# Retuning the feed-forward split: fewer half-width blocks, more blocks in the combined-product phase, and a new background budget with a full drain

A Trainium2 kernel in Tile, reviewed for correctness before it was run.

## The reference

~~~python
import math
import jax, jax.numpy as jnp
from jax import lax
import numpy as np
D_MODEL = 1024
BATCH = 1
SEQ = 512
DEPTH = 1
DEC_BATCH = 8
DEC_SEQ = 8
PAST_LEN = 4096
PAGE_SIZE = 128
D_CONV = D_MODEL
CONV_A_W = 3
D_RNN = D_MODEL
CONV_B_W = 4
N_BLK = 16
BLK = D_RNN // N_BLK
LRU_C = 8.0
N_MEM = 256
MEM_HEADS = 4
MEM_HEAD_DIM = D_MODEL // MEM_HEADS
D_FF = int(math.ceil(8 * D_MODEL / 3 / 256) * 256)
N_NORMS = 7
EPS = 1e-6
D_IN = 3 * D_CONV + D_RNN + 2 * D_MODEL
kernel_name = "hybrid_conv_rglru_xattn_decoder_step"
def rms_norm(x, g):
    xf = x.astype(jnp.float32)
    y = xf * lax.rsqrt(jnp.mean(xf * xf, axis=-1, keepdims=True) + EPS)
    return (y * g.astype(jnp.float32)).astype(x.dtype)
def causal_dwconv(x, buf, w):
    width = w.shape[0]
    t = x.shape[1]
    xp = jnp.concatenate([buf.astype(x.dtype), x], axis=1)
    y = xp[:, 0:t] * w[0]
    for k in range(1, width):
        y = y + xp[:, k:k + t] * w[k]
    return y, xp[:, t:]
def rg_lru(u, h0, w_a, b_a, w_x, b_x, lam):
    bsz, t, c = u.shape
    ub = u.reshape(bsz, t, N_BLK, BLK)
    r = jax.nn.sigmoid(jnp.einsum('btnk,nkj->btnj', ub, w_a).reshape(bsz, t, c) + b_a)
    i = jax.nn.sigmoid(jnp.einsum('btnk,nkj->btnj', ub, w_x).reshape(bsz, t, c) + b_x)
    log_a = -LRU_C * r.astype(jnp.float32) * jax.nn.softplus(-lam.astype(jnp.float32))
    a = jnp.exp(log_a)
    mult = jnp.sqrt(-jnp.expm1(2.0 * log_a))
    b = mult * (i * u).astype(jnp.float32)
    b = b.at[:, 0].add(a[:, 0] * h0.astype(jnp.float32))
    def combine(c1, c2):
        a1, b1 = c1
        a2, b2 = c2
        return a1 * a2, a2 * b1 + b2
    _, h = lax.associative_scan(combine, (a, b), axis=1)
    return h.astype(u.dtype), h[:, -1]
def mem_kv(mem, g_mem, w_kv):
    m = rms_norm(mem, g_mem)
    kv = (m @ w_kv).reshape(mem.shape[0], N_MEM, 2, MEM_HEADS, MEM_HEAD_DIM)
    return kv[:, :, 0], kv[:, :, 1]
def cross_attend(xn, mk, mv, w_q, w_o):
    bsz, t, _ = xn.shape
    q = (xn @ w_q).reshape(bsz, t, MEM_HEADS, MEM_HEAD_DIM)
    s = jnp.einsum('bthd,bmhd->bhtm', q.astype(jnp.float32), mk.astype(jnp.float32)) * (MEM_HEAD_DIM ** -0.5)
    p = jax.nn.softmax(s, axis=-1).astype(xn.dtype)
    o = jnp.einsum('bhtm,bmhd->bthd', p, mv.astype(xn.dtype)).reshape(bsz, t, D_MODEL)
    return o @ w_o
def layer(x, mk, mv, buf_a, buf_b, h0, lw):
    (g, w_in, conv_a_w, w_conv_out, conv_b_w, conv_b_b, w_gate_a, b_gate_a, w_gate_x, b_gate_x,
     lru_lambda, w_rnn_out, w_mix_out, w_q_x, w_o_x, w_ffn_in, w_ffn_out) = lw
    xn = rms_norm(x, g[0])
    proj = xn @ w_in
    cuts = [D_CONV, 2 * D_CONV, 3 * D_CONV, 3 * D_CONV + D_RNN, 3 * D_CONV + D_RNN + D_MODEL]
    hb, hc, hh, u, gc, gr = jnp.split(proj, cuts, axis=-1)
    ya, new_a = causal_dwconv(hc * hh, buf_a, conv_a_w)
    y_conv = (hb * ya) @ w_conv_out
    uc, new_b = causal_dwconv(u, buf_b, conv_b_w)
    uc = uc + conv_b_b
    hseq, h_last = rg_lru(uc, h0, w_gate_a, b_gate_a, w_gate_x, b_gate_x, lru_lambda)
    y_rnn = hseq @ w_rnn_out
    z = jax.nn.sigmoid(gc) * y_conv + jax.nn.sigmoid(gr) * y_rnn
    x = x + rms_norm(z @ w_mix_out, g[1])
    x = x + rms_norm(cross_attend(rms_norm(x, g[2]), mk, mv, w_q_x, w_o_x), g[3])
    xn = rms_norm(x, g[4])
    gate, up = jnp.split(xn @ w_ffn_in, 2, axis=-1)
    x = x + rms_norm((jax.nn.silu(gate) * up) @ w_ffn_out, g[5])
    return x, new_a, new_b, h_last
def setup_inputs(seed: int = 0) -> dict:
    key = jax.random.key(seed)
    ks = jax.random.split(key, 32)
    f32 = jnp.float32
    nrm = lambda k, shape, s: (jax.random.normal(k, shape, f32) * s)
    a_init = jax.random.uniform(ks[20], (DEPTH, D_RNN), f32, 0.9, 0.999)
    return {
        "x_prompt": nrm(ks[0], (BATCH, SEQ, D_MODEL), 1.0),
        "x_sample": nrm(ks[1], (DEC_BATCH, DEC_SEQ, D_MODEL), 1.0),
        "state_conv_a": nrm(ks[2], (DEPTH, DEC_BATCH, CONV_A_W - 1, D_CONV), 1.0),
        "state_conv_b": nrm(ks[3], (DEPTH, DEC_BATCH, CONV_B_W - 1, D_RNN), 1.0),
        "state_rglru": nrm(ks[4], (DEPTH, DEC_BATCH, D_RNN), 0.5),
        "cache_mem_k": nrm(ks[5], (DEPTH, DEC_BATCH, N_MEM, MEM_HEADS, MEM_HEAD_DIM), 1.0),
        "cache_mem_v": nrm(ks[6], (DEPTH, DEC_BATCH, N_MEM, MEM_HEADS, MEM_HEAD_DIM), 1.0),
        "mem_prompt": nrm(ks[7], (BATCH, N_MEM, D_MODEL), 1.0),
        "norm_gains": 1.0 + nrm(ks[8], (DEPTH, N_NORMS, D_MODEL), 0.05),
        "w_in": nrm(ks[9], (DEPTH, D_MODEL, D_IN), D_MODEL ** -0.5),
        "conv_a_w": nrm(ks[10], (DEPTH, CONV_A_W, D_CONV), CONV_A_W ** -0.5),
        "w_conv_out": nrm(ks[11], (DEPTH, D_CONV, D_MODEL), D_CONV ** -0.5),
        "conv_b_w": nrm(ks[12], (DEPTH, CONV_B_W, D_RNN), CONV_B_W ** -0.5),
        "conv_b_b": nrm(ks[13], (DEPTH, D_RNN), 0.01),
        "w_gate_a": nrm(ks[14], (DEPTH, N_BLK, BLK, BLK), BLK ** -0.5),
        "b_gate_a": nrm(ks[15], (DEPTH, D_RNN), 0.01),
        "w_gate_x": nrm(ks[16], (DEPTH, N_BLK, BLK, BLK), BLK ** -0.5),
        "b_gate_x": nrm(ks[17], (DEPTH, D_RNN), 0.01),
        "lru_lambda": jnp.log(a_init) - jnp.log1p(-a_init),
        "w_rnn_out": nrm(ks[18], (DEPTH, D_RNN, D_MODEL), D_RNN ** -0.5),
        "w_mix_out": nrm(ks[19], (DEPTH, D_MODEL, D_MODEL), D_MODEL ** -0.5),
        "w_kv_x": nrm(ks[21], (DEPTH, D_MODEL, 2 * D_MODEL), D_MODEL ** -0.5),
        "w_q_x": nrm(ks[22], (DEPTH, D_MODEL, D_MODEL), D_MODEL ** -0.5),
        "w_o_x": nrm(ks[23], (DEPTH, D_MODEL, D_MODEL), D_MODEL ** -0.5),
        "w_ffn_in": nrm(ks[24], (DEPTH, D_MODEL, 2 * D_FF), D_MODEL ** -0.5),
        "w_ffn_out": nrm(ks[25], (DEPTH, D_FF, D_MODEL), D_FF ** -0.5),
    }
def reference(x_prompt, x_sample, state_conv_a, state_conv_b, state_rglru, cache_mem_k, cache_mem_v,
              mem_prompt, norm_gains, w_in, conv_a_w, w_conv_out, conv_b_w, conv_b_b, w_gate_a, b_gate_a,
              w_gate_x, b_gate_x, lru_lambda, w_rnn_out, w_mix_out, w_kv_x, w_q_x, w_o_x, w_ffn_in, w_ffn_out):
    xp, xs = x_prompt, x_sample
    bsz = xp.shape[0]
    zero_a = jnp.zeros((bsz, CONV_A_W - 1, D_CONV), xp.dtype)
    zero_b = jnp.zeros((bsz, CONV_B_W - 1, D_RNN), xp.dtype)
    zero_h = jnp.zeros((bsz, D_RNN), jnp.float32)
    pa, pb, ph, pk, pv, sa, sb, sh = [], [], [], [], [], [], [], []
    for l in range(DEPTH):
        lw = (norm_gains[l], w_in[l], conv_a_w[l], w_conv_out[l], conv_b_w[l], conv_b_b[l], w_gate_a[l],
              b_gate_a[l], w_gate_x[l], b_gate_x[l], lru_lambda[l], w_rnn_out[l], w_mix_out[l], w_q_x[l],
              w_o_x[l], w_ffn_in[l], w_ffn_out[l])
        mk, mv = mem_kv(mem_prompt, norm_gains[l, 6], w_kv_x[l])
        xp, na, nb, nh = layer(xp, mk, mv, zero_a, zero_b, zero_h, lw)
        pa.append(na); pb.append(nb); ph.append(nh); pk.append(mk); pv.append(mv)
        xs, ma, mb, mh = layer(xs, cache_mem_k[l], cache_mem_v[l], state_conv_a[l], state_conv_b[l],
                               state_rglru[l], lw)
        sa.append(ma); sb.append(mb); sh.append(mh)
    return (xp, xs, jnp.stack(pa), jnp.stack(pb), jnp.stack(ph), jnp.stack(pk), jnp.stack(pv),
            jnp.stack(sa), jnp.stack(sb), jnp.stack(sh))
_drawn_inputs = setup_inputs
def setup_inputs(seed=0):
    import zlib
    import numpy as np
    out = dict(_drawn_inputs(seed))
    spreads = {}
    factors = {'b_gate_a': 21.73, 'b_gate_x': 8.0}
    for name, (base, spread) in spreads.items():
        noise = np.random.default_rng([zlib.crc32(name.encode()), seed]).standard_normal(out[name].shape)
        drawn = base * np.exp(spread * noise) if base else spread * noise
        out[name] = __import__('jax').numpy.asarray(drawn.astype(out[name].dtype))
    for name, factor in factors.items():
        out[name] = (out[name] * factor).astype(out[name].dtype)
    return out
~~~

## The kernel before

This version passed the check below.

Parts that the change does not touch are left out, as marked.

~~~python
from collections import deque
from contextlib import ExitStack
import concourse.bass as bass
import concourse.tile as tile
from concourse import mybir
from concourse._compat import with_exitstack
from concourse.masks import make_identity
F32 = mybir.dt.float32
F32R = mybir.dt.float32r
AF = mybir.ActivationFunctionType
ALU = mybir.AluOpType
AX = mybir.AxisListType
D = 1024
KT = 8
TS = 64
TP = 512
T = TS + TP
HN = T // 2
DFF = 2816
KF = DFF // 128
EPS = 1e-6
HS = (0, 320)
HW = (320, 256)
NB = 7
ORDER = (
    "k0 k1 z0 k2 g0 qA0 v0 qA4 g2 k3 qA2 g1 g3 qA5 qA6 qA1 qA3 K0 v1 qB1 qA7 K1 qB0 S0 qB3 S1 v2 K2 D0 "
    "qB4 P0 v3 qB2 qB5 sB0 V0 sB2 V1 sB1 tB0 S2 K3 S3 sA3 tB1 qB6 K4 tB2 P1 D0 sA1 D0 qB7 V2 pB2 sB3 K5 "
    "S4 V3 S5 tA3 pB0 tA1 pB1 tB3 sA2 O2 XA0 pB3 O0 D0 sA0 P2 O3 K6 V4 K7 oB0 S6 D0 V5 S7 tA2 O1 tA0 oB1 "
    "P3 pA2 oB2 pA1 O5 V6 O4 V7 pA3 XB0 pA0 O6 O7 Z0 oB3 oA0 oA1 oA2 oA3 F0 F1 F2 F3 F4 F5 F6")
BUD = {"mix": 390, "kv": 306, "q": 480, "o": 2214, "F": 390, "s": 696}
UNIT = 640
NUNITS = 59
FIRST = 0
LU = 603
NU = 600
LA = 594
NA = 592
@with_exitstack
def decoder_step(
    ctx: ExitStack,
    tc: tile.TileContext,
    x_prompt, x_sample, state_conv_a, state_conv_b, state_rglru, cache_mem_k, cache_mem_v,
    mem_prompt, norm_gains, w_in, conv_a_w, w_conv_out, conv_b_w, conv_b_b, w_gate_a, b_gate_a,
    w_gate_x, b_gate_x, lru_lambda, w_rnn_out, w_mix_out, w_kv_x, w_q_x, w_o_x, w_ffn_in, w_ffn_out,
    y_prompt, y_sample, p_conv_a, p_conv_b, p_rglru, p_mem_k, p_mem_v, s_conv_a, s_conv_b, s_rglru,
):
    nc = tc.nc
    PE, ACT, DVE, POOL = nc.tensor, nc.scalar, nc.vector, nc.gpsimd
    cst = ctx.enter_context(tc.tile_pool(name="cst", bufs=1))
    upool = ctx.enter_context(tc.tile_pool(name="units", bufs=1))
    wraw_p = ctx.enter_context(tc.tile_pool(name="wraw", bufs=5))
    whi_p = ctx.enter_context(tc.tile_pool(name="whi", bufs=4))
    wlo_p = ctx.enter_context(tc.tile_pool(name="wlo", bufs=4))
    mm_p = ctx.enter_context(tc.tile_pool(name="mm", bufs=2, space=bass.MemoryType.PSUM))
    aux_p = ctx.enter_context(tc.tile_pool(name="aux", bufs=4, space=bass.MemoryType.PSUM))
    free_units = deque(range(NUNITS))
    owner = {}
    def new(dt=F32, n=1):
        if n > 1:
            return [new(dt) for _ in range(n)]
        i = free_units.popleft()
        t = upool.tile([128, UNIT], dt, tag=f"u{i}", name=f"u{i}")
        owner[id(t)] = (i, t)
        return t
    def free(*ts):
        for t in ts:
            if isinstance(t, (list, tuple)):
                free(*t)
            else:
                i, _ = owner.pop(id(t))
                free_units.append(i)
    def mmt():
        return mm_p.tile([128, 2, 512], F32, tag="mm", name="mm")
    def auxt():
        return aux_p.tile([128, 512], F32, tag="aux", name="aux")
    def f(ap):
        return ap.bitcast(F32)
    def split(hi, lo, src):
        ACT.copy(hi, src)
        DVE.tensor_sub(lo, src, f(hi))
    def mm3(out, wh, wl, xh, xl, start, stop):
        PE.matmul(out, lhsT=wh, rhs=xh, start=start, stop=False)
        PE.matmul(out, lhsT=wh, rhs=xl, start=False, stop=False)
        PE.matmul(out, lhsT=wl, rhs=xh, start=False, stop=stop)
    def hs(h):
        return slice(HS[h], HS[h] + HW[h])
    def w2(h, j):
        return slice(j * HW[h], (j + 1) * HW[h])
    def full(xh, xl):
        return lambda k, h: (xh[k][:, h * HN:(h + 1) * HN], xl[k][:, h * HN:(h + 1) * HN])
    def fullh(xh, xl):
        return lambda k, h: (xh[k][:, hs(h)], xl[k][:, hs(h)])
    def packed(xs):
        return lambda k, h: (xs[k][h][:, w2(h, 0)], xs[k][h][:, w2(h, 1)])
    def paired(xh, xl):
        return lambda k, h: (xh[k // 2][h][:, w2(h, k % 2)], xl[k // 2][h][:, w2(h, k % 2)])
    def gemm(out, W, X, h, k0=0, nk=KT, first=True, last=True):
        wh, wl = W
        for k in range(nk):
            xh, xl = X(k0 + k, h)
            mm3(out, wh[:, k, :], wl[:, k, :], xh, xl, first and k == 0, last and k == nk - 1)
    def gemm2(ps, W, X):
        for h in range(2):
            gemm(ps[:, h, :HN], W, X, h)
    def both(ap):
        return ap[:, 0:T].rearrange("p (h n) -> p h n", h=2)
    def pair(ap, h):
        return ap[:, 0:2 * HW[h]].rearrange("p (j n) -> p j n", j=2)
    def evac3(fn, ps, dst_s, dst_p, n0=HN):
        fn(dst_s, ps[:, 0, 0:TS].rearrange("p (b t) -> p b t", t=8), 0, TS)
        fn(dst_p[:, 0:n0 - TS], ps[:, 0, TS:n0], TS, n0)
        fn(dst_p[:, n0 - TS:TP], ps[:, 1, 0:T - n0], n0, T)
    wsrc = []
    class Halves:
        def __init__(self, units, k0=0):
            self.units, self.k0 = units, k0
        def __getitem__(self, at):
            k = at[1]
            if isinstance(k, slice):
                return Halves(self.units, self.k0 + k.start)
            k += self.k0
            return self.units[k // 4][:, (k % 4) * 128:(k % 4 + 1) * 128]
    def w_cols(w, r0, nk, c0, ncol, as_is=False, keep=False):
        src = w[r0:r0 + nk * 128, c0:c0 + ncol].rearrange("(k p) c -> p k c", p=128)
        wsrc.append(([src], nk, ncol, "keep" if keep else as_is))
        return len(wsrc) - 1
    def w_blocks(srcs):
        wsrc.append((srcs, 4 * len(srcs), 128, False))
        return len(wsrc) - 1
    raw, ready = {}, {}
    ptr = {"dma": 0, "prep": 0}
    def w_dma(upto):
        while ptr["dma"] <= min(upto, len(wsrc) - 1):
            i = ptr["dma"]
            srcs, nk, ncol, _ = wsrc[i]
            t = wraw_p.tile([128, 1024], F32, tag="wraw", name="wraw")
            n = nk * ncol // len(srcs)
            for j, src in enumerate(srcs):
                dst = t[:, j * n:(j + 1) * n].rearrange("p (k c) -> p k c", c=ncol)
                src = src if isinstance(src, list) else [src]
                nc.sync.dma_start(out=dst, in_=src[0])
                for more in src[1:]:
                    nc.gpsimd.dma_start(out=dst, in_=more, accum_op=ALU.add)
            raw[i] = t
            ptr["dma"] += 1
    parts = {}
    def w_part(i, b, dma_ahead=2):
        if i >= len(wsrc) or (b == 0 and ptr["prep"] > i) or (b == 1 and i not in parts):
            return
        assert b or ptr["prep"] == i
        w_dma(i + dma_ahead)
        _, nk, ncol, as_is = wsrc[i]
        if as_is or nk * ncol < 1024:
            if b == 0:
                w_prep(i)
            return
        if b == 0:
            ptr["prep"] += 1
            t = raw.pop(i)
            hi = whi_p.tile([128, 1024], F32R, tag="whi", name="whi")
            lo = wlo_p.tile([128, 1024], F32R, tag="wlo", name="wlo")
            parts[i] = t, hi, lo
            ready[i] = hi.rearrange("p (k c) -> p k c", c=ncol), lo.rearrange("p (k c) -> p k c", c=ncol)
        t, hi, lo = parts[i] if b == 0 else parts.pop(i)
        s = slice(b * 512, b * 512 + 512)
        split(hi[:, s], lo[:, s], t[:, s])
    def w_prep(upto, dma_ahead=2):
        while ptr["prep"] <= min(upto, len(wsrc) - 1):
            i = ptr["prep"]
            w_dma(i + dma_ahead)
            _, nk, ncol, as_is = wsrc[i]
            n = nk * ncol
            t = raw.pop(i)
            ptr["prep"] += 1
            if as_is == "keep":
                hi, lo = new(F32R, 2), new(F32R, 2)
                for j in range(2):
                    split(hi[j][:, 0:512], lo[j][:, 0:512], t[:, j * 512:(j + 1) * 512])
                ready[i] = Halves(hi), Halves(lo)
                continue
            if as_is:
                ready[i] = t
                continue
            hi = whi_p.tile([128, 1024], F32R, tag="whi", name="whi")
            lo = wlo_p.tile([128, 1024], F32R, tag="wlo", name="wlo")
            split(hi[:, :n], lo[:, :n], t[:, :n])
            ready[i] = (hi[:, :n].rearrange("p (k c) -> p k c", c=ncol),
                        lo[:, :n].rearrange("p (k c) -> p k c", c=ncol))
    NEXT = object()
    PRIO = 1
    bg = deque()
    steps = []
    def drain(budget=None):
        spent = 0
        while bg and (budget is None or spent < budget):
            c, fn = bg.popleft()
            if fn is NEXT:
                if budget is not None:
                    return
                continue
            with tc.high_priority(offset=PRIO):
                fn()
            spent += c
    def step(w, pe, post=None, budget=4000, prep=True):
        steps.append((w, pe, post, budget, prep))
    def run_steps():
        nextw = 0
        manual = ExitStack()
        by_hand = False
        for w, pe, post, budget, prep in steps:
            if w:
                nextw = w[-1] + 1
            if prep in ("pair", "hand"):
                if not by_hand:
                    by_hand = True
                    drain(None)
                    w_prep(nextw - 1 + 2)
                    manual.enter_context(tc.manual_schedule(engines={PE.engine, ACT.engine, DVE.engine}))
                pe(*[ready.pop(i) for i in w])
                soon, late = post or (None, None)
                if soon:
                    soon()
                if prep == "pair":
                    w_part(nextw - 1 + 3, 0 if w else 1, 4)
                else:
                    w_prep(nextw - 1 + 3)
                if late:
                    late()
                continue
            if not prep:
# ... lines 231 to 238 left out
    ident = cst.tile([128, 128], F32, name="ident")
    ones_f = cst.tile([128, 128], F32, name="ones_f")
    eps_t = cst.tile([128, 1], F32, name="eps_t")
    gT = cst.tile([128, 56], F32, name="gT")
    vecs = cst.tile([128, 88], F32, name="vecs")
    h0x = cst.tile([128, KT, 9], F32, name="h0x")
    stA = cst.tile([128, 128], F32, name="stA")
    stB = cst.tile([128, 192], F32, name="stB")
    sto = cst.tile([128, KT, 54], F32, name="sto")
    sp4 = cst.tile([128, 8], F32, name="sp4")
    sp8 = cst.tile([128, 8], F32, name="sp8")
    small = cst.tile([128, 80], F32, name="small")
    rs = cst.tile([128, 40], F32, name="rs")
# ... lines 252 to 282 left out
    def startup():
        log_exp()
        xs = x_sample.rearrange("b t d -> (b t) d")
        X = [whi_p.tile([128, 1024], F32, tag="whi", name="x0"), whi_p.tile([128, 1024], F32, tag="whi", name="x1"),
             wlo_p.tile([128, 1024], F32, tag="wlo", name="x2"), new(n=2), new(n=2)]
# ... lines 288 to 321 left out
        scr = wlo_p.tile([128, 1024], F32, tag="wlo", name="sq")
        N = [64, 128, 128, 128, 128]
# ... lines 324 to 347 left out
        def prep_w():
# ... lines 349 to 351 left out
            hi = whi_p.tile([128, 1024], F32R, tag="whi", name="whi")
            lo = wlo_p.tile([128, 1024], F32R, tag="wlo", name="wlo")
# ... lines 354 to 369 left out
        W = [ready.pop(0)]
# ... lines 371 to 663 left out
    M = {}
# ... lines 665 to 835 left out
    for h in (h0, h1):
        for n in range(KT):
            step([w_cols(w_mix_out[0], 0, KT, n * 128, 128)], *proj_half(n, fullh(z_h, z_l), h, 1, after_mix),
                 budget=BUD["mix"])
            if (h, n) in extra:
                step([], extra[h, n], budget=0)
    A = {}
# ... lines 843 to 845 left out
    def kv_k(n):
# ... lines 847 to 855 left out
        def post():
# ... lines 857 to 859 left out
            c = n // 2
            box["kv"] = box.get("kv", 0) + 1
            if box["kv"] == 8:
                free(mem_h, mem_l)
            kt_h[c], kt_l[c] = new(F32R), new(F32R)
# ... lines 865 to 883 left out
    def kv_v(c, part):
# ... lines 885 to 895 left out
        def post():
# ... lines 897 to 908 left out
            free(vf)
            box["kv"] = box.get("kv", 0) + 1
            if box["kv"] == 8:
                free(mem_h, mem_l)
        return pe, post
# ... lines 914 to 933 left out
    def pa_scores(h, b):
# ... lines 935 to 947 left out
        st = cst.tile([128, 8], F32, tag=f"pst{h % 2}", name="pst")
# ... lines 949 to 987 left out
    S = {}
# ... lines 989 to 1026 left out
    def sa_softmax(g):
        ps = S.pop("ps")
        s1, s2 = new(), new()
        st = S["st", g] = cst.tile([128, 8], F32, tag=f"sst{g % 2}", name="sst")
# ... lines 1031 to 1105 left out
    def o_step(n, h):
        step([w_cols(w_o_x[0], 0, KT, n * 128, 128)], *proj_half(n, packed(oo), h, 3, after_o), budget=BUD["o"])
    gg_h, gg_l = [None] * KF, [None] * KF
    x2_s = tc.dram_tile([HW[1], D], F32, name="x2_s")
    x3n = fullh(x3n_h, x3n_l)
    t_h, t_l = [None] * KT, [None] * KT
    L, R = slice(0, HN), slice(HN, T)
# ... lines 1113 to 1144 left out
    PARTS = {"s1": ("EU", "OU"), "s2": ("EG", "EU", "OU"), "s3": ("EG", "EU"), "s4": ("EG", "OG", "EU", "OU")}
# ... lines 1146 to 1150 left out
    FF = {}
# ... lines 1152 to 1159 left out
    def ffn_pair(j):
# ... lines 1161 to 1191 left out
        N, TT = (x3n_h, x3n_l), (t_h, t_l)
# ... lines 1193 to 1230 left out
    def token(a):
        i = int(a[-1])
        h = {"A": 0, "B": 1}.get(a[1])
        if a[0] == "q":
            step([w_cols(w_q_x[0], 0, KT, i * 128, 128)], *proj_q(i, h), budget=BUD["q"])
        elif a[0] == "k":
            for n in (2 * i, 2 * i + 1):
                step([w_cols(w_kv_x[0], 0, KT, n * 128, 128)], *kv_k(n), budget=BUD["kv"])
        elif a[0] == "g":
            step([], lambda: A.pop(("nat", i))(), budget=0)
        elif a[0] == "v":
            for part in range(2):
                step([w_cols(w_kv_x[0], part * 512, 4, D + i * 256, 256)], *kv_v(i, part), budget=BUD["kv"])
        elif a[0] in "stp":
            fn = {"s": pa_scores, "t": pa_trans, "p": pa_pv}[a[0]]
            step([], lambda: fn(i, h), budget=BUD["s"])
        elif a[0] == "o":
            for n in (2 * i, 2 * i + 1):
                o_step(n, h)
        elif a[0] in "KV":
            c = (cache_mem_k if a[0] == "K" else cache_mem_v)[0, i].rearrange("m a d -> m (a d)")
            fn = sa_ktrans if a[0] == "K" else sa_pv
            step([w_cols(c, j * 128, 1, 0, D, a[0] == "K") for j in range(2)], lambda *W: fn(i, W), budget=BUD["s"])
        elif a[0] == "F":
            for up in range(2):
                step(wf(i, up), *ffn_half(i, up, 1), budget=BUD["F"])
        else:
            fn = {"S": sa_scores, "P": sa_ptrans, "O": sa_otrans, "X": lambda i: x1_in(h),
                  "Z": lambda i: sa_fin(), "D": lambda i: drain(None), "z": lambda i: sa_zero()}[a[0]]
            step([], lambda: fn(i), budget=BUD["s"])
    for a in ORDER.split():
        token(a)
    for j in range(NB):
        for up in range(2):
            step(wf(j, up), *ffn_half(j, up, 0), budget=2200)
# ... lines 1266 to 1268 left out
    F = {}
    G, GF = fullh(gg_h, gg_l), full(gg_h, gg_l)
# ... lines 1271 to 1402 left out
    sp = [spill(i, c4) for c4 in range(2) for i in range(2)]
    for part, js in enumerate((range(NB, 7), range(7, 14), range(14, KF))):
        ffn_pairs(js)
        if part < 2:
# ... lines 1407 to 1433 left out
_INS = ['x_prompt', 'x_sample', 'state_conv_a', 'state_conv_b', 'state_rglru', 'cache_mem_k', 'cache_mem_v',
# ... lines 1435 to 1437 left out
_OUTS = [(1, 512, 1024), (8, 8, 1024), (1, 1, 2, 1024), (1, 1, 3, 1024), (1, 1, 1024), (1, 1, 256, 4, 256),
         (1, 1, 256, 4, 256), (1, 8, 2, 1024), (1, 8, 3, 1024), (1, 8, 1024)]
def kernel(**inputs):
# ... lines 1441 to 1445 left out
    for name in _INS:
        a = _np.ascontiguousarray(inputs[name])
        arrays[f"in_{name}_dram"] = a
        args.append(nc.dram_tensor(f"in_{name}_dram", a.shape, mybir.dt.from_np(a.dtype), kind="ExternalInput").ap())
    for i, shape in enumerate(_OUTS):
        args.append(nc.dram_tensor(f"out_{i}_dram", shape, F32, kind="ExternalOutput").ap())
# ... lines 1452 to 1456 left out
~~~

## The change

The feed-forward input projection runs its first `NB` blocks one token half at a time, so the tensor engine has work on half 1 while half 0 is still being normalised. The remaining blocks go through the cheaper path, which builds its weights from the sums in `PARTS`. This version lowers `NB` from 7 to 5, so blocks 5 and 6 join that path. With fewer `F` steps to hide the pending background work, it raises their budget from 390 to 800 and ends the order with `D0`, so that everything queued is emitted before half 0 starts.

~~~diff
--- before.py
+++ after.py
@@ -20,15 +20,15 @@
 KF = DFF // 128
 EPS = 1e-6
 HS = (0, 320)
 HW = (320, 256)
-NB = 7
+NB = 5
 ORDER = (
     "k0 k1 z0 k2 g0 qA0 v0 qA4 g2 k3 qA2 g1 g3 qA5 qA6 qA1 qA3 K0 v1 qB1 qA7 K1 qB0 S0 qB3 S1 v2 K2 D0 "
     "qB4 P0 v3 qB2 qB5 sB0 V0 sB2 V1 sB1 tB0 S2 K3 S3 sA3 tB1 qB6 K4 tB2 P1 D0 sA1 D0 qB7 V2 pB2 sB3 K5 "
     "S4 V3 S5 tA3 pB0 tA1 pB1 tB3 sA2 O2 XA0 pB3 O0 D0 sA0 P2 O3 K6 V4 K7 oB0 S6 D0 V5 S7 tA2 O1 tA0 oB1 "
-    "P3 pA2 oB2 pA1 O5 V6 O4 V7 pA3 XB0 pA0 O6 O7 Z0 oB3 oA0 oA1 oA2 oA3 F0 F1 F2 F3 F4 F5 F6")
-BUD = {"mix": 390, "kv": 306, "q": 480, "o": 2214, "F": 390, "s": 696}
+    "P3 pA2 oB2 pA1 O5 V6 O4 V7 pA3 XB0 pA0 O6 O7 Z0 oB3 oA0 oA1 oA2 oA3 F0 F1 F2 F3 F4 D0")
+BUD = {"mix": 390, "kv": 306, "q": 480, "o": 2214, "F": 800, "s": 696}
 UNIT = 640
 NUNITS = 59
 FIRST = 0
 LU = 603
~~~

## The check

The check is the build for the chip, then a run in the instruction-level simulator with its race detector on. The run must end, and the outputs must be finite and agree with the reference within bounds. The ways it can end:

A. it passes
B. a data race: two accesses to the same memory (SBUF, PSUM or DRAM) that nothing orders, a PSUM bank conflict among them
C. a semaphore race: a wait that different increments can meet, or an increment or clear that is not ordered with a wait and can change what the wait sees
D. deadlock or hang: instructions wait on each other for ever, whether the build finds the cycle, the simulator stops, or the run times out
E. NaN or inf turns up in an output or on the way
F. wrong values: finite, but they differ from the reference by more than the check allows
G. a read of memory that was never written or still holds another tile's data, or an access out of bounds
H. the build refuses the kernel: no space, an operand or instruction that the hardware rules do not allow, or a check of the builder such as low-precision accumulation
I. the chip stops the program with an error

## The review, before the run

**Coverage of the blocks.** `KF` is 22. `F0`–`F4` call `ffn_half(i, up, 1)`, and `for j in range(NB)` calls `ffn_half(j, up, 0)` for blocks 0–4. The part list `(range(NB, 7), range(7, 14), range(14, KF))` now gives 5–6, 7–13 and 14–21. Each block is produced once over both halves. Leaving the tail at `F6` would have mixed two paths on blocks 5 and 6, but both edits agree.

**Half 0 inputs ready in emission order.** `drain(budget)` returns at each `NEXT`, so the number of steps matters as well as cost. The old order had 14 `F` steps (5460 of budget); the new one has 10 (8000). Ten steps could stop short of the last marker. `D0` calls `drain(None)`, which skips every `NEXT` and empties the queue. The half 0 steps therefore follow all pending work. The token parses: `int("0")`, with `h` None and unused.

**Entry into the hand-ordered region.** The first combined step now follows the half steps, ahead of the part 0 output GEMM. On entry `drain(None)` runs first, so any `t_h`/`t_l` work left in `bg` is emitted before use. The ten half 0 steps at budget 2200 also give it room. If `t` were built only inside the part 0 output steps, `t_h` would still hold None. That code is not shown, but a `range(NB, 7)` placed before those steps only makes sense if `t` exists by then.

**Weight pointers.** Entry runs `w_prep(nextw - 1 + 2)`, so `ptr["prep"]` is at least `nextw + 2`. The step then calls `w_part(nextw - 1 + 3, ...)`, which is index `nextw + 2`. `assert b or ptr["prep"] == i` holds on equality, and a larger pointer returns early. Seven products per block give 14 half-loads for two blocks, or seven full loads if they are packed in twos. Loads then alternate with empty steps and end on `b == 1`, so no half-split weight is left in `parts`. The even case already ran for 14–21. A seven-row output weight is 896 columns, below 1024, so it takes the whole-tile `w_prep` route, as it should after 7–13.

**Weight slots.** With one weight per step, `whi` and `wlo` hold indices `nextw-1` to `nextw+2`: four live, four buffers. `wraw` with `dma_ahead` 4 reaches `nextw+6`: five waiting, five buffers. This is unchanged from the passing pairs.

**Accumulating weight DMAs.** Two more blocks use `accum_op=ALU.add` onto a tile that `nc.sync` has just written. The Trainium skill's DMA page requires the earlier transfer's completion before an accumulate on the same bytes. Both transfers name the same tracked `wraw` tile, so the framework inserts that wait, as it did for 15 blocks before.

**Units.** There are 59. While blocks 5 and 6 run, a rough count is 14 for `gg`, 16 for `x3n`, 16 for `t` and about 4 for the residual: 50, plus scratch. The first four groups are the same as at the end of the old half 0 phase if `t` was already built there. Later pairs also carry partial outputs, less whatever the spill releases. During the `F` steps the new version holds 10 `gg` units where the old held 14. An empty `free_units` would fail the build, but this point looks no tighter than ones that passed.

**PSUM and manual order.** `mm` takes four banks and `aux` four, all eight. The pair code and output steps have run under manual order. The spills may fall inside that region too; program order with tracked tiles should still be acyclic.

**Layout and numerics.** Half blocks use columns 0–320 and 320–576; combined blocks use 288-column halves. `G` and `GF` view the same `gg` tiles, and parts 1 and 2 already used combined blocks. The products keep the hi/lo three-pass split, so two more blocks add negligible error.

**Least trusted place.** The part 0 combined phase before the output GEMM and spills: its unit count and the readiness of `t` rest on unseen lines.

A 77%, B 2%, C 1%, D 7%, E 1%, F 3%, G 2%, H 6%, I 1%.

Forecast: A.

## The result

The version passed the check. It also gave the right result on a Trainium2 chip.

## An earlier try

An earlier version of this change read memory that it had not written, or went out of bounds:

~~~text
RuntimeError: Attempt to read data for sbuf tensor u10_8533 (id: 997) accessed memory that's potentially conflicting with
  - u10_7412 (line 62, id: 816)
~~~

From that version to this one:

~~~diff
--- before.py
+++ after.py
@@ -20,19 +20,19 @@
 KF = DFF // 128
 EPS = 1e-6
 HS = (0, 320)
 HW = (320, 256)
 NB = 5
 ORDER = (
     "k0 k1 z0 k2 g0 qA0 v0 qA4 g2 k3 qA2 g1 g3 qA5 qA6 qA1 qA3 K0 v1 qB1 qA7 K1 qB0 S0 qB3 S1 v2 K2 D0 "
     "qB4 P0 v3 qB2 qB5 sB0 V0 sB2 V1 sB1 tB0 S2 K3 S3 sA3 tB1 qB6 K4 tB2 P1 D0 sA1 D0 qB7 V2 pB2 sB3 K5 "
     "S4 V3 S5 tA3 pB0 tA1 pB1 tB3 sA2 O2 XA0 pB3 O0 D0 sA0 P2 O3 K6 V4 K7 oB0 S6 D0 V5 S7 tA2 O1 tA0 oB1 "
-    "P3 pA2 oB2 pA1 O5 V6 O4 V7 pA3 XB0 pA0 O6 O7 Z0 oB3 oA0 oA1 oA2 oA3 F0 F1 F2 F3 F4")
+    "P3 pA2 oB2 pA1 O5 V6 O4 V7 pA3 XB0 pA0 O6 O7 Z0 oB3 oA0 oA1 oA2 oA3 F0 F1 F2 F3 F4 D0")
 BUD = {"mix": 390, "kv": 306, "q": 480, "o": 2214, "F": 800, "s": 696}
 UNIT = 640
 NUNITS = 59
 FIRST = 0
 LU = 603
 NU = 600
 LA = 594
 NA = 592
 @with_exitstack
~~~

## Which parts matter

Each of these was run through the same check:

- the change without its part at lines 24 to 24 (from `NB = 7`) of the kernel before: read memory that it had not written, or went out of bounds ("RuntimeError: Attempt to read data for sbuf tensor u5_9431 (id: 1118) accessed memory that's potentially conflicting with /   - u5_8435 (line 62, id: 973)")
- the change without its part at lines 29 to 30 (from `"P3 pA2 oB2 pA1 O5 V6 O4 V7 pA3 XB0 pA0 O6 O7 Z0 oB3 oA0 oA1 oA2 oA3 F`) of the kernel before: passed the check

## Why

The version passes because every block of the feed-forward projection is written on both halves before it is read, and because the background queue is emptied before half 0 begins. The runs test both points.

**The drain before half 0.** The earlier try differs from this version in one token: its order ends at `F4`, with no `D0`. It failed with "Attempt to read data for sbuf tensor u10_8533 (id: 997) accessed memory that's potentially conflicting with" an earlier `u10` tile. That tile comes from `upool.tile` in `new`, which hands out reused units. Adding `D0` removed the failure.

`D0` becomes a step whose body is `drain(None)`. With `budget` None, the loop neither stops on cost nor returns at `NEXT`, so everything then in `bg` is emitted. Dependencies follow the order in which the code emits accesses. A read emitted ahead of its queued write therefore has no write to wait for, and finds bytes of the unit's former owner. This fits the message.

**Why a larger budget was not enough.** Ten `F` steps at 800 allow 8000, against 14 at 390, which is 5460. Yet the earlier try, with the larger sum, fell short. The run without the edits at lines 29 to 30 kept `F0`–`F6`, 390 and no `D0` with `NB = 5`, and it passed.

Two parts of `drain` make the number of steps count. A budgeted call returns at a `NEXT`, so it crosses at most one marker. It also runs an item to its end however far that exceeds the budget, so an expensive item uses a whole step at either budget. The runs do not say which of the two dominated. They do show that `NB = 5` alone does not cause the failure.

**Coverage of the blocks.** The ranges are `range(NB, 7)`, `range(7, 14)` and `range(14, KF)`, with `for j in range(NB)` for half 0 and the `F` tokens for half 1. With `NB = 5` and `F0`–`F4`, blocks 0–4 get two halves and 5–21 get the combined path.

The run that kept `NB = 7` with the shortened order failed on `u5_9431`. There, blocks 5 and 6 get half 0 only. No `F5` or `F6` step writes columns 320–576, and `range(7, 7)` is empty. A read of those columns would give just this kind of error, although the message does not name the tile's role.

The opposite mismatch is harmless to the check. `NB = 5` with `F0`–`F6` computes half 1 of blocks 5 and 6 twice and passed. So the shortened order needs the lower `NB`, while the lower `NB` does not need the shortened order.

**Weights, units and PSUM.** These were already used by 15 combined blocks, and the passing build shows that the 59 units suffice. As far as the shown code goes, the weight pointers hold because an empty pair step finishes the split that the step with a weight before it began, through `parts.pop(i)`; the lines that build the pair steps are not shown. The accumulating DMA and the plain one before it write the same tracked `wraw` tile.

**Not settled.** It is not known which tile `u10_8533` or `u5_9431` was, or which queued item came late. The new version with `D0` but the old budget of 390 was not run, so the need for 800 is unknown. By the code, `drain(None)` would empty the queue at either value.

## On a chip

The result states that this version gave the right values on a Trainium2 chip, so its correctness there does not rest on the simulator alone. The Trainium skill's DMA page says that two DMAs through one engine are not ordered without a completion wait, so the accumulating weight loads rest on the waits that the framework inserts. Nothing shown says how the other variants behave on a chip, or whether the change saves time.

## The review in hindsight

The forecast was right. The deciding step was "Ten steps could stop short of the last marker", followed by the observation that `drain(None)` skips every `NEXT` and empties the queue. The earlier try shows that the drain is needed: without `D0` the same version was stopped at a read of bytes that still belonged to another tile, although its budget sum is larger than that of the kernel before. Whether it stopped short at a marker or at an expensive item is not shown.

One point was incomplete. "Leaving the tail at F6 would have mixed two paths on blocks 5 and 6, but both edits agree" is true as far as it goes but weighs that mismatch alone. The run with that tail passed. The dangerous direction is the other one, `NB = 7` with the order ending at `F4`, where half 1 of blocks 5 and 6 is never written. Listing which step writes columns 320–576 of each block, for both mismatches, would have told them apart before any run.

The least trusted place was named as the part 0 combined phase. The earlier try points instead to the queue before half 0, which the review had itself closed, and rightly for this version. That closure rests on one token, which the review could have said. Both failing variants ended in G, but they lack parts that this version has, so they do not contradict the 2% given to G.

## What to carry to other kernels

When steps are removed from a schedule that also drains a background queue, count the steps as well as their summed budget. A drain that stops at markers, or that finishes an expensive item past its budget, can depend on the number of calls as well as on the sum: here ten steps at 800 without a final drain failed where 14 at 390 passed. When a split point and a list of tokens describe the same range, check both directions of mismatch and ask which one leaves columns unwritten, because doing work twice passed here while omitting it did not.
